# A change to a kernel

A Trainium2 kernel in Tile. Each change is traced through the code before it is run; then its result is given, and at the end why.

## The inputs

From the reference program:

~~~python
D_MODEL = 1024
BATCH = 1
SEQ = 1024
DEPTH = 2
N_MIXERS = 2
A_HEADS = 8
A_HEAD_DIM = 128
A_WIDTH = A_HEADS * A_HEAD_DIM
A_KV_LATENT = 256
IDX_HEADS = 8
IDX_DIM = 64
TOPK_MAX = 256
Q_BLOCK = 128
A_IN_COLS = A_WIDTH + A_KV_LATENT + IDX_HEADS * IDX_DIM + IDX_DIM + IDX_HEADS + A_WIDTH
B_HEADS = 4
B_WIDTH = 2 * D_MODEL
B_V_DIM = B_WIDTH // B_HEADS
B_QK_DIM = B_V_DIM // 2
B_QK_COLS = 2 * B_HEADS * B_QK_DIM
CONV_WIDTH = 4
CHUNK = 64
B_IN_COLS = B_QK_COLS + B_WIDTH + 2 * B_HEADS + B_WIDTH + B_WIDTH
N_A_LAYERS = (DEPTH + 1) // 2
N_B_LAYERS = DEPTH // 2
DEEPNORM_ALPHA = (2 * DEPTH) ** 0.25
DEEPNORM_BETA = (8 * DEPTH) ** -0.25
NORM_EPS = 1e-5
kernel_name = "dsa_mlstm_interleaved_deepnorm"
_drawn_inputs = setup_inputs
def setup_inputs(seed: int = 0) -> dict:
    key = jax.random.key(seed)
    ks = jax.random.split(key, 20)
    f32 = jnp.float32
    def nrm(k, shape, scale):
        return jax.random.normal(k, shape, f32) * scale
    nA, nB = N_A_LAYERS, N_B_LAYERS
    return {
        "x": nrm(ks[0], (BATCH, SEQ, D_MODEL), 1.0),
        "a_w_in": nrm(ks[1], (nA, D_MODEL, A_IN_COLS), D_MODEL ** -0.5),
        "a_kv_norm_g": 1.0 + nrm(ks[2], (nA, A_KV_LATENT), 0.02),
        "a_w_uk": nrm(ks[3], (nA, A_HEADS, A_HEAD_DIM, A_KV_LATENT), A_KV_LATENT ** -0.5),
        "a_w_uv": nrm(ks[4], (nA, A_HEADS, A_KV_LATENT, A_HEAD_DIM), A_KV_LATENT ** -0.5),
        "a_w_out": nrm(ks[5], (nA, A_WIDTH, D_MODEL), A_WIDTH ** -0.5 * DEEPNORM_BETA),
        "a_ln_g": 1.0 + nrm(ks[6], (nA, D_MODEL), 0.02),
        "a_ln_b": nrm(ks[7], (nA, D_MODEL), 0.02),
        "b_w_in": nrm(ks[8], (nB, D_MODEL, B_IN_COLS), D_MODEL ** -0.5),
        "b_i_bias": nrm(ks[9], (nB, B_HEADS), 0.1),
        "b_f_bias": jnp.linspace(3.0, 6.0, B_HEADS, dtype=f32)[None, :] + nrm(ks[10], (nB, B_HEADS), 0.1),
        "b_conv_w": nrm(ks[11], (nB, CONV_WIDTH, B_QK_COLS), CONV_WIDTH ** -0.5),
        "b_conv_b": nrm(ks[12], (nB, B_QK_COLS), 0.02),
        "b_head_norm_g": 1.0 + nrm(ks[13], (nB, B_HEADS, B_V_DIM), 0.02),
        "b_w_out": nrm(ks[14], (nB, B_WIDTH, D_MODEL), B_WIDTH ** -0.5 * DEEPNORM_BETA),
        "b_ln_g": 1.0 + nrm(ks[15], (nB, D_MODEL), 0.02),
        "b_ln_b": nrm(ks[16], (nB, D_MODEL), 0.02),
    }
def setup_inputs(seed=0):
    import zlib
    import numpy as np
    out = dict(_drawn_inputs(seed))
    spreads = {}
    factors = {'a_kv_norm_g': 8.0,
     'a_ln_g': 2.698,
     'b_i_bias': 200.0,
     'b_conv_b': 47.271,
     'b_head_norm_g': 85.546,
     'b_ln_g': 23.449,
     'b_ln_b': 23.425,
     'a_ln_b': 3.792}
    for name, (base, spread) in spreads.items():
        noise = np.random.default_rng([zlib.crc32(name.encode()), seed]).standard_normal(out[name].shape)
        drawn = base * np.exp(spread * noise) if base else spread * noise
        out[name] = __import__('jax').numpy.asarray(drawn.astype(out[name].dtype))
    for name, factor in factors.items():
        out[name] = (out[name] * factor).astype(out[name].dtype)
    return out
~~~

## The kernel

This version passes the check below. Parts that the changes do not touch are left out, as marked.

~~~python
from contextlib import ExitStack
import numpy as np
import concourse.bacc as bacc
import concourse.bass as bass
import concourse.tile as tile
from concourse import mybir
from concourse._compat import with_exitstack
from concourse.masks import make_identity
F32 = mybir.dt.float32
F32R = mybir.dt.float32r
BF16 = mybir.dt.bfloat16
I32 = mybir.dt.int32
AF = mybir.ActivationFunctionType
OP = mybir.AluOpType
T, D = 1024, 1024
NB = 8
EPS = 1e-5
ALPHA = float(4 ** 0.25)
KTOP = 256
A_H, A_HD, A_C = 8, 128, 256
I_H, I_D = 8, 64
B_H, B_QK, B_V = 4, 256, 512
BIG = 1e30
FILL = -1e38
@with_exitstack
def trunk(ctx, tc, I, out):
    nc = tc.nc
    PE, DVE, ACT, POOL, SP = nc.tensor, nc.vector, nc.scalar, nc.gpsimd, nc.sync
    consts = ctx.enter_context(tc.tile_pool(name="consts", bufs=1))
    dram = ctx.enter_context(tc.tile_pool(name="dram", bufs=1, space=bass.MemoryType.DRAM))
    ps = ctx.enter_context(tc.tile_pool(name="ps", bufs=1, space=bass.MemoryType.PSUM))
    xp = ctx.enter_context(tc.tile_pool(name="xp", bufs=16))
    wctx = ExitStack()
    wp = wctx.enter_context(tc.tile_pool(name="wp", bufs=3))
    def ps_a(name="pa"):
        return ps.tile([128, 512], F32, name=name, tag="a", bufs=4)
    def ps_y(name="py"):
        return ps.tile([128, 2, 512], F32, name=name, tag="y", bufs=2)
    def slab(name, dt=F32, shape=(128, 1024)):
        return xp.tile(list(shape), dt, name=name, tag="x", bufs=16)
    def f32(ap):
        return ap.bitcast(F32)
    def split_sb(src, h, l, eng=None):
        ACT.activation(h, src, AF.Copy)
        (eng or DVE).tensor_tensor(l, src, f32(h), op=OP.subtract)
    def mm3(o, sh, sl, mh, ml, start, stop):
        PE.matmul(o, lhsT=sh, rhs=mh, start=start, stop=False)
        PE.matmul(o, lhsT=sh, rhs=ml, start=False, stop=False)
        PE.matmul(o, lhsT=sl, rhs=mh, start=False, stop=stop)
    def load_w(src, shape, pool_l=False):
        st = wp.tile(list(shape), F32, name="w_st", tag="st", bufs=2)
        h = wp.tile(list(shape), F32R, name="w_h", tag="wh", bufs=3)
        l = wp.tile(list(shape), F32R, name="w_l", tag="wl", bufs=3)
        SP.dma_start(st[:], src)
        ACT.activation(h[:], st[:], AF.Copy)
        (POOL if pool_l else DVE).tensor_tensor(l[:], st[:], f32(h[:]), op=OP.subtract)
        return h, l
    ident = consts.tile([128, 128], F32, name="ident")
    make_identity(nc, ident)
    def rsqrt(x, n, pool, pre):
        t = pool.tile([128, n], I32, name=pre + "t", tag=pre + "t", bufs=2)
        y = pool.tile([128, n], F32, name=pre + "y", tag=pre + "y", bufs=2)
        u = pool.tile([128, n], F32, name=pre + "u", tag=pre + "u", bufs=2)
        DVE.tensor_scalar(t[:], x.bitcast(I32), 1, None, op0=OP.logical_shift_right)
        DVE.tensor_scalar(y[:].bitcast(I32), t[:], -1.0, 1597463007.0, op0=OP.mult, op1=OP.add)
        for i in range(3):
            DVE.tensor_tensor(u[:], y[:], y[:], op=OP.mult)
            DVE.scalar_tensor_tensor(u[:], u[:], -0.5, x, op0=OP.mult, op1=OP.mult)
            DVE.scalar_tensor_tensor(y[:], u[:], 1.5, y[:], op0=OP.add, op1=OP.mult)
        return y
    def rsqrt_act(x, pool, pre):
        y = pool.tile([128, 1], F32, name=pre + "y", tag=pre + "y", bufs=2)
        u = pool.tile([128, 1], F32, name=pre + "u", tag=pre + "u", bufs=2)
        ACT.activation(u[:], x, AF.Sqrt)
        DVE.reciprocal(y[:], u[:])
        DVE.tensor_tensor(u[:], y[:], y[:], op=OP.mult)
        DVE.scalar_tensor_tensor(u[:], u[:], -0.5, x, op0=OP.mult, op1=OP.mult)
        DVE.scalar_tensor_tensor(y[:], u[:], 1.5, y[:], op0=OP.add, op1=OP.mult)
        return y
    qctx = ExitStack()
    qp = qctx.enter_context(tc.tile_pool(name="qp", bufs=8, side="right"))
    actx = ExitStack()
    ap_ = actx.enter_context(tc.tile_pool(name="ap", bufs=1))
    z_dram = dram.tile([A_H, 128, 1024], F32, name="z_dram")
    xh_dram = dram.tile([NB, 128, 1024], F32, name="xh_dram")
    kv_g = consts.tile([128, 2], F32, name="kv_g")
# ... lines 87 to 90 left out
    def acc_view(c, hf, m):
        return yq[c][:m, hf, :] if c < 2 else aq[c - 2][hf][:m, :]
    zero = ap_.tile([128, 512], BF16, name="zero", tag="z", bufs=2)
# ... lines 94 to 96 left out
    for k in range(8):
        xs = ap_.tile([128, 1024], F32, name="xs", tag="p", bufs=4)
        st = wp.tile([128, 456], F32, name="w_st", tag="st", bufs=2)
        wh = wp.tile([128, 456], F32R, name="w_h", tag="wh", bufs=3)
        wl = wp.tile([128, 456], F32R, name="w_l", tag="wl", bufs=3)
        h, l = slab("xh", F32R), slab("xl", F32R)
        wcut, xcut = ((0, 128, 456), (0, 512, 1024)) if k == 0 else ((0, 456), (0, 1024))
        for i in range(len(wcut) - 1):
# ... lines 105 to 108 left out
            split_sb(xs[:, s], h[:, s], l[:, s])
        xh.append(h)
        xl.append(l)
        for c, hf in ([(c, hf) for hf in range(2) for c in range(4)] if k == 0 else
                      [(c, hf) for c in range(4) for hf in range(2)]):
# ... lines 114 to 117 left out
    def proj_T(src, pool_l=False):
        wh, wl = load_w(src, [128, 8, 128], pool_l)
        y = ps_y()
        for k in range(8):
            for hf in range(2):
                s = slice(hf * 512, hf * 512 + 512)
                mm3(y[:, hf, :], wh[:, k, :], wl[:, k, :], xh[k][:, s], xl[k][:, s], k == 0, k == 7)
        return y[:].rearrange("p a b -> p (a b)")
    qs = [qp.tile([128, 1024], F32R, name="qs", tag="q", bufs=8) for _ in range(8)]
    def stack_q(j, parts):
        for odd in range(2):
            q = qs[2 * j + odd]
            hp = slice(64, 128) if odd else slice(0, 64)
            lp = slice(0, 64) if odd else slice(64, 128)
            for src, t0, n in parts:
                o = slice(t0, t0 + n)
                ACT.activation(q[hp, o], src[hp], AF.Copy)
                DVE.tensor_tensor(q[lp, o], src[hp], f32(q[hp, o]), op=OP.subtract)
    KH = ap_.tile([128, 1024], F32R, name="KH", tag="c", bufs=4)
    KL = ap_.tile([128, 1024], F32R, name="KL", tag="c", bufs=4)
    wrow = ap_.tile([128, 1024], F32, name="wrow", tag="p", bufs=4)
# ... lines 139 to 152 left out
    wcol = consts.tile([128, 8, 8], F32, name="wcol")
# ... lines 154 to 157 left out
    nd = ap_.tile([128, 1024], F32, name="nd", tag="p", bufs=4)
    POOL.iota(nd[:], pattern=[[1, 1024]], base=-896, channel_multiplier=-1,
              allow_small_or_imprecise_dtypes=True)
    M = [ap_.tile([128, 128 * (b + 1)], F32, name=f"M{b}", tag=f"M{b}") for b in range(NB)]
# ... lines 162 to 166 left out
    def scores(b):
# ... lines 168 to 170 left out
        for ch in range(nch):
            o = slice(ch * w, ch * w + w)
            for h in range(8):
# ... lines 174 to 177 left out
                if h % 2 == 0:
                    r2 = ap_.tile([128, 2, 512], F32, name="r", tag="z", bufs=2)
                r = r2[:, h % 2, :]
                ACT.activation(r[:, :w], a[:, :w], AF.Relu)
                if h == 0:
                    DVE.tensor_scalar(M[b][:, o], r[:, :w], wcol[:, b, h:h + 1], None, op0=OP.mult)
                else:
                    DVE.scalar_tensor_tensor(M[b][:, o], r[:, :w], wcol[:, b, h:h + 1], M[b][:, o],
# ... lines 186 to 188 left out
    def z_unit(h):
        y = proj_T(I["w_z"][h], True)
        z = ap_.tile([128, 1024], F32, name="zs", tag="p", bufs=4)
        ACT.activation(z[:], y, AF.Silu)
        SP.dma_start(z_dram[h], z[:])
    sel_state = {}
    def sel_init(g, blocks, on_act):
        n = len(blocks)
        cand = ap_.tile([128, n], I32, name=f"cand{g}", tag=f"cand{g}")
        cnt = ap_.tile([128, n], F32, name=f"cnt{g}", tag=f"cnt{g}")
        t = ap_.tile([128, n], I32, name=f"selt{g}", tag=f"selt{g}")
        junk = ap_.tile([128, 1024], BF16, name="junk", tag="tl" if on_act else "th", bufs=4)
        POOL.memset(junk[:, 0:1], 0.0)
        DVE.memset(cand[:], 0)
        sel_state[g] = (blocks, on_act, cand, cnt, t, junk)
    def sel_step(g, bit):
        blocks, on_act, cand, cnt, t, junk = sel_state[g]
        for i, b in enumerate(blocks):
# ... lines 207 to 210 left out
            else:
                DVE.tensor_scalar(j, M[b][:], f32(cand[:, i:i + 1]), None, op0=OP.is_ge,
                                  op1=OP.add, accum_out=cnt[:, i:i + 1])
        if on_act:
# ... lines 215 to 218 left out
        if bit == 31:
            DVE.tensor_scalar(t[:], cnt[:], thr, -1.0, op0=OP.is_lt, op1=OP.mult)
            nxt = (1 << 30) - ((1 << 31) if on_act else 0)
            DVE.tensor_scalar(cand[:], t[:], nxt, None, op0=OP.bitwise_xor)
        else:
            nxt = (1 << (bit - 1)) if bit else (-(1 << 31) if on_act else 0)
# ... lines 225 to 227 left out
    def wide():
        return ap_.tile([128, 1024], F32, name="wide", tag="z", bufs=2)
    def sel_final(g):
# ... lines 231 to 233 left out
        gt = ap_.tile([128, n], F32, name=f"gt{g}", tag=f"cnt{g}")
        def count(thr, op):
            for i, b in enumerate(blocks):
                DVE.tensor_scalar(junk[:, :128 * (b + 1)], M[b][:], thr[:, i:i + 1], None,
                                  op0=op, op1=OP.add, accum_out=gt[:, i:i + 1])
        if on_act:
            nx = ap_.tile([128, n], F32, name=f"nx{g}", tag=f"nx{g}")
            pr = ap_.tile([128, n], I32, name=f"pr{g}", tag=f"pr{g}")
# ... lines 242 to 244 left out
            count(nx, OP.is_ge)
            DVE.tensor_scalar(pr[:], gt[:], KTOP - 0.5, None, op0=OP.is_ge)
            DVE.copy_predicated(v, pr[:], nx[:])
        count(v, OP.is_gt)
        need = ap_.tile([128, n], F32, name=f"need{g}", tag=f"selt{g}")
        DVE.tensor_scalar(need[:], gt[:], -1.0, float(KTOP), op0=OP.mult, op1=OP.add)
        for i, b in enumerate(blocks):
            w = 128 * (b + 1)
            eq, pf = (wide()[:, :w] for _ in range(2))
            DVE.tensor_scalar(eq, M[b][:], v[:, i:i + 1], None, op0=OP.is_equal)
            DVE.tensor_tensor_scan(pf, eq, eq, 0.0, op0=OP.add, op1=OP.bypass)
            DVE.scalar_tensor_tensor(eq, pf, need[:, i:i + 1], eq, op0=OP.is_le, op1=OP.mult)
            DVE.scalar_tensor_tensor(eq, M[b][:], v[:, i:i + 1], eq, op0=OP.is_le, op1=OP.subtract)
            DVE.scalar_tensor_tensor(M[b][:], eq, -BIG, nd[:, 896 - 128 * b:1024], op0=OP.mult,
                                     op1=OP.min)
    ckh = ckl = None
    ckf = []
    ckss = ap_.tile([128, 8], F32, name="ckss", tag="ckss")
    def ckv_a():
        w = [load_w(I["w_ckv"][i], [128, 4, 256], True) for i in range(2)]
        for tp in range(4):
            if tp % 2 == 0:
                ckf.append(ap_.tile([128, 4, 256], F32, name="ckf", tag="z", bufs=2))
# ... lines 268 to 279 left out
    def ckv_b():
        nonlocal ckh, ckl
        ckh = [ap_.tile([128, 1024], F32R, name="ckh", tag="c", bufs=4) for _ in range(2)]
        ckl = [ap_.tile([128, 1024], F32R, name="ckl", tag="c", bufs=4) for _ in range(2)]
        DVE.tensor_scalar(ckss[:], ckss[:], 1.0 / A_C, EPS, op0=OP.mult, op1=OP.add)
        rs = rsqrt(ckss[:], 8, ap_, "ck")
        for tb in range(8):
            cf = ckf[tb // 4][:, tb % 4, :]
            DVE.tensor_scalar(cf, cf, rs[:, tb:tb + 1], None, op0=OP.mult)
        for tp in range(4):
            at = ps_a("ckt")
# ... lines 291 to 295 left out
            for ct in range(2):
                src = at[:, ct * 256:ct * 256 + 256]
                ACT.activation(ckh[ct][:, o], src, AF.Copy, scale=kv_g[:, ct:ct + 1])
                DVE.scalar_tensor_tensor(ckl[ct][:, o], src, kv_g[:, ct:ct + 1], f32(ckh[ct][:, o]),
                                         op0=OP.mult, op1=OP.subtract)
    q = [None] * 8
    def q_unit(h):
        y = proj_T(I["w_q"][h], True)
        q[h] = qp.tile([128, 1024], F32, name="qf", tag="q", bufs=8)
        ACT.activation(q[h][:], y, AF.Copy, scale=float(A_HD ** -0.5 * 2.0 ** (h + 1)))
    kT, V, Vf, uw = {}, {}, {}, {}
    def load_u(p):
        uw[p] = load_w(I["w_ukv"][p], [128, 2, 2, 256])
# ... lines 309 to 322 left out
    def v_piece(p, i):
        uh, ul = uw[p]
        half, sp = divmod(i, 2)
        if sp == 0:
            V.setdefault(p, []).append((slab("vh", F32R, (128, 4, 256)),
                                        slab("vl", F32R, (128, 4, 256))))
        vh, vl = V[p][half]
        if i == 0:
            Vf[p] = ap_.tile([128, 4, 256], F32, name="vf", tag="z", bufs=2)
# ... lines 332 to 343 left out
    def q_split(h, eng=POOL):
        qh, ql = slab("qh", F32R), slab("ql", F32R)
        split_sb(q[h][:], qh[:], ql[:], eng)
        qsp[h] = (qh, ql)
    og = [None] * 8
    def z_load(h):
        og[h] = qp.tile([128, 1024], F32, name="og", tag="q", bufs=8)
        SP.dma_start(og[h][:], z_dram[h])
    PR = {}
    pcnt = []
    def soft(h, g):
# ... lines 355 to 357 left out
        P = []
        for b in (2 * g, 2 * g + 1):
# ... lines 360 to 368 left out
            i = len(pcnt) % 6
            pcnt.append(b)
            if i < 4:
                p = ap_.tile([128, 1024], F32, name="p", tag="p", bufs=4)
            else:
                p = wp.tile([128, 1024], F32, name="p", tag=("wh", "wl")[i - 4], bufs=3)
            pv = p[:, :n].rearrange("p (a b) -> p a b", a=nch)
            mx = ap_.tile([128, 1], F32, name="mx", tag="mx", bufs=4)
            sm = ap_.tile([128, 1], F32, name="sm", tag="sm", bufs=4)
# ... lines 378 to 382 left out
            DVE.reciprocal(sm[:], sm[:])
            (POOL if b in (4, 6, 7) else DVE).tensor_scalar(p[:, :n], p[:, :n], sm[:, 0:1], None, op0=OP.mult)
            P.append(p)
        PR[h, g] = P
    def attend(h, g):
        P = PR.pop((h, g))
# ... lines 389 to 391 left out
        for jp in range(g + 1):
# ... lines 393 to 401 left out
            th = ap_.tile([128, 512], F32R, name="pth", tag="th", bufs=4)
            tl = ap_.tile([128, 512], F32R, name="ptl", tag="tl", bufs=4)
# ... lines 404 to 406 left out
            if last:
                pf = ap_.tile([128, 128], F32, name="pf", tag="pf", bufs=3)
# ... lines 409 to 448 left out
    for p in range(1, 4):
        extra[8 * p - 5].append(lambda p=p: load_u(p))
        for i in range(4):
            extra[8 * p - 4 + i].append(lambda p=p, i=i: v_piece(p, i))
    soft(*steps[0])
    soft(*steps[1])
    for i, (h, g) in enumerate(steps):
# ... lines 456 to 458 left out
        for f in extra[i]:
            f()
    actx.close()
    x2ctx = ExitStack()
    x2p = x2ctx.enter_context(tc.tile_pool(name="x2p", bufs=16))
    lctx = ExitStack()
    lp = lctx.enter_context(tc.tile_pool(name="lp", bufs=1))
    lnA = consts.tile([128, 2, 8], F32, name="lnA")
    SP.dma_start(lnA[:], I["a_lnT"])
    W = []
    for k in range(8):
        st = wp.tile([128, 1024], F32, name="w_st", tag="st", bufs=2)
        SP.dma_start(st[:], I["a_w_out"][k])
        h, l = slab("woh", F32R), slab("wol", F32R)
        for n in (slice(0, 512), slice(512, 1024)):
            split_sb(st[:, n], h[:, n], l[:, n], POOL)
        W.append((h, l))
    def x2tile(name, dt=F32R):
        return x2p.tile([128, 4, 512], dt, name=name, tag="x2", bufs=8)
    X1 = [[(x2tile("x1h"), x2tile("x1l")) for _ in range(2)] for _ in range(2)]
    x1 = [[tuple(v[:, k % 4, :] for v in X1[k // 4][i]) for i in range(2)] for k in range(8)]
    def ln_stats(r, pool, pre):
        st = pool.tile([128, 2, 6], F32, name=pre + "st", tag=pre + "st", bufs=2)
        mv = pool.tile([128, 2], F32, name=pre + "mv", tag=pre + "mv", bufs=2)
        for i in range(2):
            DVE.bn_stats(st[:, i, :], r[:, i * 512:i * 512 + 512])
        DVE.bn_aggr(mv[:], st[:].rearrange("p a b -> p (a b)"))
        DVE.tensor_scalar(mv[:, 1:2], mv[:, 1:2], EPS, None, op0=OP.add)
        return mv, rsqrt_act(mv[:, 1:2], pool, pre + "r")
    for b in range(NB):
        t = slice(b * 128, b * 128 + 128)
        xr = lp.tile([128, 1024], F32, name="xr", tag="xr", bufs=1)
        SP.dma_start(xr[:], I["x"][t, :])
        oh = wp.tile([128, 8, 128], F32R, name="oh", tag="wh", bufs=3)
        ol = wp.tile([128, 8, 128], F32R, name="ol", tag="wl", bufs=3)
# ... lines 494 to 499 left out
                mm3(y[:, hf, :], oh[:, h, :], ol[:, h, :], W[h][0][:, n], W[h][1][:, n], h == 0, h == 7)
        r = lp.tile([128, 1024], F32, name="r", tag="r", bufs=2)
        DVE.scalar_tensor_tensor(r[:], xr[:], ALPHA, y[:].rearrange("p a b -> p (a b)"),
                                 op0=OP.mult, op1=OP.add)
        mv, rs = ln_stats(r, lp, "la")
        DVE.tensor_scalar(r[:], r[:], mv[:, 0:1], rs[:, 0:1], op0=OP.subtract, op1=OP.mult)
        SP.dma_start(xh_dram[b], r[:])
        for c4 in range(2):
            a = ps_a("xt")
            for c in range(4):
                PE.transpose(a[:, c * 128:c * 128 + 128], r[:, (c4 * 4 + c) * 128:(c4 * 4 + c) * 128 + 128],
                             ident[:])
            for c in range(4):
                k = c4 * 4 + c
                v = a[:, c * 128:c * 128 + 128]
                ACT.activation(v, v, AF.Identity, scale=lnA[:, 0, k:k + 1], bias=lnA[:, 1, k:k + 1])
            av = a[:].rearrange("p (c t) -> p c t", c=4)
            h, l = (v[:, :, (b % 4) * 128:(b % 4) * 128 + 128] for v in X1[c4][b // 4])
            ACT.activation(h, av, AF.Copy)
            DVE.tensor_tensor(l, av, f32(h), op=OP.subtract)
    lctx.close()
    qctx.close()
    vctx, bctx = ExitStack(), ExitStack()
    vb = vctx.enter_context(tc.tile_pool(name="vb", bufs=1, side="right"))
    bp = bctx.enter_context(tc.tile_pool(name="bp", bufs=1, side="right"))
    X_dram = dram.tile([B_H, NB, 128, 2312], F32, name="X_dram")
    qk_dram = dram.tile([B_H, 128, 4, 1024], F32, name="qk_dram")
    G_dram = dram.tile([B_H, NB, 128, 4, 128], F32, name="G_dram")
    D_dram = dram.tile([B_H, 128, 1024], F32, name="D_dram")
    row_dram = dram.tile([2, B_H, 1024], F32, name="row_dram")
    r_dram = dram.tile([NB, 128, 1024], F32, name="r_dram")
    dec_dram = dram.tile([2, B_H, NB], F32, name="dec_dram")
    conv_w = consts.tile([128, 16, 4], F32, name="conv_w")
    SP.dma_start(conv_w[:], I["conv_w"])
    conv_b = consts.tile([128, 16], F32, name="conv_b")
    SP.dma_start(conv_b[:], I["conv_b"])
    hn_g = consts.tile([128, 16], F32, name="hn_g")
    SP.dma_start(hn_g[:], I["hn_g"])
    bias = consts.tile([36, 1], F32, name="bias")
    SP.dma_start(bias[:], I["if_bias"])
    one_zero = consts.tile([128, 4], F32, name="one_zero")
    POOL.memset(one_zero[:, 0:1], 1.0)
    POOL.memset(one_zero[:, 1:4], 0.0)
    acol = consts.tile([128, NB, B_H], F32, name="acol")
    emcol = consts.tile([128, NB, B_H], F32, name="emcol")
    wscol = consts.tile([128, B_H, NB], F32, name="wscol")
    dec = consts.tile([128, B_H, NB], F32, name="dec")
    GC, GV = [], []
    def gates():
# ... lines 549 to 551 left out
        li = bp.tile([4, 1024], F32, name="li", tag="li")
        small = consts.tile([4, 2 * NB], F32, name="small")
        for i in range(2):
            ACT.activation(li[:, i * 512:i * 512 + 512], y[i][0:4], AF.Identity, bias=bias[0:4, 0:1])
        R = [bp.tile([36, 1024], F32, name=f"f{i}", tag=f"f{i}") for i in range(5)]
        F = [r[32:36, :] for r in R]
# ... lines 558 to 562 left out
        ACT.activation(e, e, AF.Exp, scale=-1.0)
        DVE.tensor_scalar(u, e, 1.0, None, op0=OP.add)
        DVE.tensor_scalar(d, u, 1.0, None, op0=OP.subtract)
        ACT.activation(u, u, AF.Ln)
        DVE.scalar_tensor_tensor(zz, d, 0.0, e, op0=OP.is_equal, op1=OP.mult)
        DVE.tensor_scalar(d, d, 1e-30, None, op0=OP.max)
        DVE.reciprocal(d, d)
        DVE.tensor_tensor(u, u, e, op=OP.mult)
        DVE.tensor_tensor(u, u, d, op=OP.mult)
        DVE.tensor_tensor(u, u, zz, op=OP.add)
        lf, m, b, A, keep = (r[0:4, :] for r in R)
        DVE.scalar_tensor_tensor(fx, fx, 0.0, u, op0=OP.min, op1=OP.subtract)
# ... lines 575 to 578 left out
        DVE.tensor_tensor_scan(b, keep, lf, 0.0, op0=OP.mult, op1=OP.add)
        DVE.tensor_tensor(A, m, b, op=OP.subtract)
# ... lines 581 to 585 left out
        DVE.tensor_tensor(g.rearrange("p (c t) -> p c t", c=NB), A.rearrange("p (c t) -> p c t", c=NB),
                          mprev[:, :, None].to_broadcast([4, NB, 128]), op=OP.subtract)
        ACT.activation(g, g, AF.Exp, scale=-1.0)
        ACT.activation(m, m, AF.Exp, scale=-1.0)
# ... lines 590 to 597 left out
    def gate_cols():
# ... lines 599 to 605 left out
        DVE.tensor_copy(emcol[:], a[:, 32:64].rearrange("p (c h) -> p c h", c=NB))
        for t_, i in ((dec, 0), (wscol, 1)):
            SP.dma_start(t_[:].rearrange("p h c -> p (h c)"),
                         dec_dram[i].rearrange("h c -> (h c)").partition_broadcast(128))
        DVE.tensor_tensor(wscol[:], acol[:].rearrange("p c h -> p h c"), wscol[:], op=OP.subtract)
        ACT.activation(wscol[:], wscol[:], AF.Exp)
    def gate_tables():
        for h in range(B_H):
            Ab = ci_tile("Ab", F32)
            SP.dma_start(Ab[:], row_dram[0, h].partition_broadcast(128))
            Av = Ab[:].rearrange("p (c t) -> p c t", c=NB)
            POOL.affine_select(Av, Av, pattern=[[0, NB], [1, 128]], compare_op=OP.is_ge, fill=BIG, base=0,
                               channel_multiplier=-1)
            for c in range(NB):
                ACT.activation(Av[:, c, :], Av[:, c, :], AF.Exp, scale=-1.0, bias=acol[:, c, h:h + 1])
            SP.dma_start(D_dram[h], Ab[:])
    XH, XL, XK, XP, XN = 512, 1412, 516, 772, 900
    VE = [(vb.tile([128, 2, 258], F32R, name=f"vh{i}", tag=f"vh{i}"),
           vb.tile([128, 2, 258], F32R, name=f"vl{i}", tag=f"vl{i}")) for i in range(2)]
# ... lines 625 to 628 left out
    def v_unit(c0, c1, on_slabs):
# ... lines 630 to 633 left out
        for i in range(8 // g):
            st = wp.tile([128, g, n], F32, name="v_st", tag="st", bufs=2)
            SP.dma_start(st[:], I["w_vg"][:, g * i:g * i + g, c0:c1])
            if i < 3 and not on_slabs:
                wh = wp.tile([128, g, n], F32R, name="v_h", tag="wh", bufs=3)
                wl = wp.tile([128, g, n], F32R, name="v_l", tag="wl", bufs=3)
# ... lines 640 to 645 left out
        if nv < n:
            G = slab("G", F32, (128, NB, 36))
            GC.append(G)
            POOL.memset(G[:, :, 4:32], 0.0)
        h, j0 = divmod(c0, 512)
# ... lines 651 to 671 left out
    TT = {}
    XT = []
    def right_factors(j):
        b1 = bp.tile([128, 2, 512], F32, name="b1", tag="b1")
        b2 = bp.tile([128, 2, 512], F32, name="b2", tag="b2")
        for b_, k in ((b1, j), (b2, 4 + j)):
            for i in range(2):
                h, l = x1[k][i]
                DVE.tensor_tensor(b_[:, i], f32(h[:]), f32(l[:]), op=OP.add)
        f = bp.tile([128, 2, 512], F32, name="tf", tag="tf")
        DVE.tensor_tensor(f[:, 0], b1[:, 1], b1[:, 0], op=OP.subtract)
# ... lines 683 to 694 left out
    def v_unit7(h):
        A = {n: (4 * (i % 2), (h + i // 2) * 512) for i, n in enumerate(("A11", "A12", "A21", "A22"))}
        u, u3 = x2tile("u", F32), x2tile("u3", F32)
        kept = {}
        def load(n, j):
            if (n, j) in kept:
                return kept[n, j]
            k, c = A[n]
            t = wp.tile([128, 2, 512], F32, name="f_st", tag="st", bufs=2)
            SP.dma_start(t[:], I["w_vg"][:, k + 2 * j:k + 2 * j + 2, c:c + 512])
            return t
        def factor(j, first, *more, keep=None):
            t = load(first, j)
            for op, n in more:
                o = vs.tile([128, 2, 512], F32, name=keep, tag=keep, bufs=2) if keep else t
                DVE.tensor_tensor(o[:], t[:], load(n, j)[:], op=op)
                t = o
            if keep:
                kept[keep, j] = t
            wh = wp.tile([128, 2, 512], F32R, name="f_h", tag="wh", bufs=3)
            wl = wp.tile([128, 2, 512], F32R, name="f_l", tag="wl", bufs=3)
            split_sb(t[:], wh[:], wl[:])
            return wh, wl
        def put(i, tb, a, p):
            c = sa.tile([128, 512], F32, name="c", tag="u", bufs=3)
            DVE.tensor_tensor(c[:], a, p, op=OP.add)
            vh, vl = VE[tb % 2]
            cv = c[:].rearrange("p (j n) -> p j n", j=2)
            ACT.activation(vh[:, :, 0:256], cv, AF.Copy)
            DVE.tensor_tensor(vl[:, :, 0:256], cv, f32(vh[:, :, 0:256]), op=OP.subtract)
            for o, v in ((XH, vh), (XL, vl)):
                SP.dma_start(X_dram[h + i, tb, :, o:o + XK], f32(v[:].rearrange("p j n -> p (j n)")))
        def p1(tb, p):
            ACT.activation(u[:, tb], p, AF.Copy)
        def p2(tb, p):
            put(0, tb, u[:, tb], p)
        def p6(tb, p):
            DVE.tensor_tensor(u[:, tb], u[:, tb], p, op=OP.add)
        def p7(tb, p):
            DVE.tensor_tensor(u3[:, tb], u[:, tb], p, op=OP.add)
        def p4(tb, p):
            put(1, tb, u3[:, tb], p)
        def p5(tb, p):
            put(1, 4 + tb, u3[:, tb], p)
            DVE.tensor_tensor(u[:, tb], u[:, tb], p, op=OP.add)
        def p3(tb, p):
            put(0, 4 + tb, u[:, tb], p)
        add, sub = OP.add, OP.subtract
        for n, (right, done, left) in enumerate((
# ... lines 744 to 751 left out
            for j in range(2):
                if right == "T2":
                    t = load("A21", j)
                    kept["S1", j] = s1 = vs.tile([128, 2, 512], F32, name="S1", tag="S1", bufs=2)
                    DVE.tensor_tensor(s1[:], t[:], load("A22", j)[:], op=add)
                wh, wl = factor(j, *left, keep="S2" if right == "T2" else None)
                for tb in range(4):
                    t = slice(tb * 128, tb * 128 + 128)
# ... lines 760 to 764 left out
    class Pair:
        def __init__(self, src, i, n, out, post):
            self.src, self.i, self.n, self.out, self.post = src, i, n, out, post
            self.spare = []
        def prep0(self):
            S = [128, 2, 512]
            s1, s2 = (wp.tile(S, F32, name="p_st", tag="st", bufs=2) for _ in range(2))
            for s, i in ((s1, self.i), (s2, self.i + 1)):
                SP.dma_start(s[:].rearrange("p a b -> p (a b)"), self.src[i].rearrange("p k c -> p (k c)"))
            self.s, self.L = (s1, s2), {}
            self.group(s1[:], "A11", "A12")
        def group(self, src, a, b):
            S = [128, 2, 512]
            g = (wp.tile(S, F32R, name="p_h", tag="wh", bufs=3),
                 wp.tile(S, F32R, name="p_l", tag="wl", bufs=3))
            split_sb(src, g[0][:], g[1][:])
            self.L[a], self.L[b] = (g, 0), (g, 1)
        def prep1(self):
            s1, s2 = self.s
            f = self.f = sa.tile([128, 3, 512], F32, name="p_f", tag="pf")
            DVE.tensor_tensor(f[:, 1], s2[:, 0], s2[:, 1], op=OP.add)
            DVE.tensor_tensor(f[:, 0], f[:, 1], s1[:, 0], op=OP.subtract)
            self.group(f[:, 0:2], "S2", "S1")
            DVE.tensor_tensor(s2[:, 0], s1[:, 0], s2[:, 0], op=OP.subtract)
            DVE.tensor_tensor(f[:, 2], s1[:, 1], f[:, 0], op=OP.subtract)
        def prep2(self):
            self.group(self.s[1][:], "S3", "A22")
        def prep3(self):
            g3 = (sa.tile([128, 512], F32R, name="p_h3", tag="h3"),
                  sa.tile([128, 512], F32R, name="p_l3", tag="l3"))
            split_sb(self.f[:, 2], g3[0][:], g3[1][:])
            self.L["S4"] = (g3, None)
        def product(self, o, left, right):
            g, e = self.L[left]
            h, l = ((x[:] if e is None else x[:, e]) for x in g)
            for k in range(4):
                c = slice(k * 128, k * 128 + 128)
                mm3(o, h[:, c], l[:, c], *TT[right, k], k == 0, k == 3)
            return o
        def plus(self, u, p):
            t = self.tile("u", 3)
            DVE.tensor_tensor(t, u, p, op=OP.add)
            return t
        def tile(self, tag, bufs):
            if self.spare:
                return self.spare.pop(0)
            return sa.tile([128, 512], F32, name=tag, tag=tag, bufs=bufs)[:]
        def last(self, between):
            R = [row_tile("u") for _ in range(2)]
# ... lines 814 to 825 left out
        def s1(self):
            p = self.product(ps_a("p1")[:], "A11", "B11")
            self.u1 = self.tile("u", 3)
            ACT.activation(self.u1, p, AF.Copy)
        def s2(self):
            self.out(0, 0, self.u1, self.product(ps_a("p2")[:], "A12", "B21"))
        def s6(self):
            self.u2 = self.plus(self.u1, self.product(ps_a("p6")[:], "S2", "T2"))
        def s5(self):
            self.y = ps_y("ys")
            self.product(self.y[:, 0], "S1", "T1")
        def s7(self):
            self.u3 = self.plus(self.u2, self.product(ps_a("p7")[:], "S3", "T3"))
            self.out(1, 1, self.u3, self.y[:, 0])
        def s4(self):
            self.out(1, 0, self.u3, self.product(ps_a("p4")[:], "A22", "T4"))
        def s3(self, post=True):
            u = self.u2
            DVE.tensor_tensor(u, u, self.product(self.y[:, 1], "S4", "B22"), op=OP.add)
            self.out(0, 1, u, self.y[:, 0])
            if post:
                self.post()
    def row_tile(name):
        return sp.tile([128, 1024], F32, name=name, tag="y", bufs=5)
    SG = {}
    def o_pair(h, i, n):
        t = SG[h, i] = []
        def out(r, c, a, p):
            if not t:
                t.extend([row_tile("sg"), row_tile("sg")])
            d = t[r][:, c * 512:c * 512 + 512]
            DVE.tensor_tensor(d, a, p, op=OP.add)
            ACT.activation(d, d, AF.Sigmoid)
        return Pair(I["w_o"], 4 * h + 2 * i, n, out, lambda: None)
    def z_pair(h, i, n):
        def out(r, c, a, p):
            t = SG[h, i]
            vt = 2 * i + r
            d = t[r][:, c * 512:c * 512 + 512]
            z = pair.tile("z", 1)
            DVE.tensor_tensor(z, a, p, op=OP.add)
            ACT.activation(z, z, AF.Silu)
            DVE.scalar_tensor_tensor(d, z, hn_g[:, 4 * h + vt:4 * h + vt + 1], d,
                                     op0=OP.mult, op1=OP.mult)
        def post():
            for r, t in enumerate(SG.pop((h, i))):
                SP.dma_start(G_dram[h][:, :, 2 * i + r, :].rearrange("c p t -> p c t"),
                             t[:].rearrange("p (c t) -> p c t", c=NB))
        pair = Pair(I["w_z1"], 4 * h + 2 * i, n, out, post)
        return pair
    def qk_pair(h, i, n):
        t = []
        def out(r, c, a, p):
            if not t:
                t.extend([row_tile("yq"), row_tile("yq")])
            DVE.tensor_tensor(t[r][:, c * 512:c * 512 + 512], a, p, op=OP.add)
        def post():
            for r, y in enumerate(t):
                w = 4 * h + 2 * i + r
                acc = row_tile("acc")
                ACT.activation(acc[:], y[:], AF.Identity, scale=conv_w[:, w, 3:4], bias=conv_b[:, w:w + 1])
                for j in range(1, 4):
                    DVE.scalar_tensor_tensor(acc[:, j:], y[:, 0:1024 - j], conv_w[:, w, 3 - j:4 - j],
                                             acc[:, j:], op0=OP.mult, op1=OP.add)
                ACT.activation(acc[:], acc[:], AF.Silu)
                SP.dma_start(qk_dram[h][:, 2 * i + r, :], acc[:])
        return Pair(I["w_qk"], 4 * h + 2 * i, n, out, post)
    class ChunkInputs:
        def __init__(self, h, g):
            self.h, self.g = h, g
        def load(self):
            h, o = self.h, slice(self.g * 512, self.g * 512 + 512)
            qk, e = x2tile("cqk", F32), x2tile("ce", F32)
            self.qk = [qk[:, i, :] for i in range(4)]
            self.Dt, self.gb, self.ph, self.pl = (e[:, i, :] for i in range(4))
            SP.dma_start(qk[:, 2:4, :], qk_dram[h][:, 2:4, o])
            SP.dma_start(qk[:, 0:2, :], qk_dram[h][:, 0:2, o])
            SP.dma_start(self.Dt, D_dram[h][:, o])
            SP.dma_start(self.gb, row_dram[1, h, o].partition_broadcast(128))
        def put(self, o, n, c0, nc_, t):
            SP.dma_start(X_dram[self.h][c0:c0 + nc_, :, o:o + n].rearrange("c p t -> p c t"),
                         f32(t).rearrange("p (c t) -> p c t", c=nc_))
# ... lines 908 to 942 left out
    def load_w2(k, st, h, l):
        SP.dma_start(st[:], I["b_w_out"][k])
        split_sb(st[:], h[:], l[:])
        return h, l
# ... lines 947 to 956 left out
    v_unit(1536, 1792, False)
    bctx.close()
    actx, sctx = ExitStack(), ExitStack()
    sa = actx.enter_context(tc.tile_pool(name="sa", bufs=1))
    vs = vctx.enter_context(tc.tile_pool(name="vs", bufs=1, side="right"))
    v_unit7(0)
    vctx.close()
    sp = sctx.enter_context(tc.tile_pool(name="sp", bufs=1, side="right"))
    def ci_tile(name, dt):
        return sp.tile([128, 1024], dt, name=name, tag="ci", bufs=2)
    order = ctx.enter_context(ExitStack())
    order.enter_context(tc.manual_schedule(engines={PE.engine}))
    qk = [(qk_pair, h, i) for h in range(B_H) for i in range(2)]
    oz = [[(f, h, i) for f in (o_pair, z_pair)] for h in range(B_H) for i in range(2)]
    todo = qk[:3] + oz[0] + qk[3:5] + oz[1] + qk[5:7] + oz[2] + qk[7:] + sum(oz[3:], [])
    pairs = [f(h, i, n) for n, (f, h, i) in enumerate(todo)]
    units = {n: ChunkInputs(u // 2, u % 2) for u, n in enumerate((3, 4, 7, 8, 11, 12, 15, 17))}
    staged = {}
    def w2_stage(k, st):
        staged[k] = st
        SP.dma_start(st, I["b_w_out"][k])
    def w2_split(k):
        W2[k] = slab("wo2", F32R), slab("wo2", F32R)
        split_sb(staged.pop(k), *(v[:] for v in W2[k]))
    p = pairs[0]
    for f in (p.prep0, p.prep1, p.prep2, p.prep3, p.s1, p.s2):
        f()
    for n, p in enumerate(pairs[:-1]):
        q = pairs[n + 1]
        u = units.get(n)
        if n + 1 in units:
# ... lines 988 to 1002 left out
        if u:
            u.scores()
        if q != pairs[-1]:
            q.s1()
        if u:
            u.keys(0)
        p.s4()
        q.prep2()
        if q != pairs[-1]:
            q.s2()
        if u:
# ... lines 1014 to 1016 left out
    ST, IN = {}, {}
    def views(q, hi, lo, G):
        qs = [q[:, i * 128:i * 128 + 128] for i in range(4)] if q is not None else None
        k = [v[:, XK + i * 128:XK + i * 128 + 128] for v in (hi, lo) for i in range(2)]
        p = [v[:, XP:XP + 128] for v in (hi, lo)]
        vh, vl = (v[:, 0:XK].rearrange("p (j n) -> p j n", j=2) for v in (hi, lo))
        return qs, k, p, vh, vl, G
    order.close()
    seam = ctx.enter_context(ExitStack())
    seam.enter_context(tc.manual_schedule(engines={e.engine for e in (PE, ACT, DVE, SP)}))
    X0 = {}
    def between(i):
        if i == 0:
            for h in range(2):
                X0[h] = slab("X0", F32R), slab("X0", F32R)
                for v, o in zip(X0[h], (XH, XL)):
                    SP.dma_start(f32(v[:, 0:XN]), X_dram[h, 0, :, o:o + XN])
        if i < 2:
            w2_split(2 * i)
            w2_split(2 * i + 1)
    w2_stage(6, row_tile("w2_st")[:])
    pairs[-1].last(between)
    actx.close()
    x2ctx.close()
    wctx.close()
    mp = ctx.enter_context(tc.tile_pool(name="mp", bufs=1))
    def m_load(h, c):
        if (h, c) in ((0, 0), (1, 0)):
            q, v = None, X0[h]
        else:
            X = mp.tile([128, XL + XN], F32R, name="X", tag="X", bufs=3)
            o = 0 if c else XH
            SP.dma_start(f32(X[:, o:]), X_dram[h, c][:, o:])
            q, v = X[:, 0:XH], (X[:, XH:XH + XN], X[:, XL:XL + XN])
        G = mp.tile([128, 512], F32, name="sG", tag="sG", bufs=4)
        SP.dma_start(G[:], G_dram[h, c].rearrange("p v t -> p (v t)"))
        IN[h, c] = views(q, *v, G)
    def next_loads(s):
        if s + 1 < len(steps):
            hp1, c1 = steps[s + 1]
            for h in (2 * hp1, 2 * hp1 + 1):
                m_load(h, c1)
    steps = [(hp, c) for hp in range(2) for c in range(NB)]
    next_loads(0)
    pairs[-1].post()
    next_loads(-1)
    lnt = [mp.tile([128, 1024], F32, name=n, tag=n) for n in ("ga", "ba")]
    def lnt_load():
        for t_, n in zip(lnt, ("a_ln_g", "a_ln_b")):
            SP.dma_start(t_[:], I[n].partition_broadcast(128))
            DVE.tensor_scalar(t_[:], t_[:], ALPHA, None, op0=OP.mult)
    def s4(name):
        return mp.tile([128, 1024], F32, name=name, tag="s4", bufs=3)
    def w2m():
        return ep.tile([128, 1024], F32R, name="wo2", tag="w2", bufs=8)
    def m_num(h, c, hr, ss):
        q, _, p, vh, vl, _ = IN[h, c]
# ... lines 1074 to 1084 left out
    def m_update(h, c):
# ... lines 1086 to 1088 left out
        if c == 0:
            ST[h] = (mp.tile([128, 2, 2, 258], F32, name="Cf", tag="Cf", bufs=2),
                     mp.tile([128, 2, 2, 258], F32R, name="Ch", tag="Ch", bufs=2),
                     mp.tile([128, 2, 2, 258], F32R, name="Cl", tag="Cl", bufs=2))
# ... lines 1093 to 1103 left out
    def m_den(hp, c, hr, ss):
        den = mp.tile([128, 2], F32, name="den", tag="den", bufs=2)
        dn = hr[:, :, 0, 256]
        DVE.tensor_tensor(den[:], dn, emcol[:, c, 2 * hp:2 * hp + 2], op=OP.max)
        DVE.scalar_tensor_tensor(den[:], dn, -1.0, den[:], op0=OP.mult, op1=OP.max)
        DVE.scalar_tensor_tensor(den[:], den[:], EPS * B_V, den[:], op0=OP.mult, op1=OP.mult)
        DVE.tensor_tensor(den[:], den[:], ss[:], op=OP.add)
        DVE.tensor_scalar(den[:], den[:], 1.0 / B_V, None, op0=OP.mult)
        rs = rsqrt(den[:], 2, mp, "mr")
        for e in range(2):
            ACT.activation(hr[:, e, :, 0:256], hr[:, e, :, 0:256], AF.Copy, scale=rs[:, e:e + 1])
    def m_tail(h, c, hr):
        G = IN.pop((h, c))[5]
        e = h % 2
        at = ps_a("hT")
        for vt in range(4):
            PE.transpose(at[:, vt * 128:vt * 128 + 128],
                         hr[:, e, vt // 2, (vt % 2) * 128:(vt % 2) * 128 + 128], ident[:])
        hT = mp.tile([128, 512], F32, name="hT", tag="hT", bufs=1)
        DVE.tensor_tensor(hT[:], at[:], G[:], op=OP.mult)
        oh = mp.tile([128, 512], F32R, name="oh", tag="oh", bufs=2)
        ol = mp.tile([128, 512], F32R, name="ol", tag="ol", bufs=2)
        split_sb(hT[:], oh[:], ol[:])
        return oh, ol
    def out_mm(y, s, hp, O, ks):
        for k in ks:
            oh, ol = O[k // 4]
            c = slice((k % 4) * 128, (k % 4) * 128 + 128)
            w = W2[8 * hp + k]
            mm3(y[:, :s.stop - s.start], oh[:, c], ol[:, c], w[0][:, s], w[1][:, s], k == 0, k == 7)
    class Out:
        def __init__(self, hp, b, O):
            self.hp, self.b, self.O = hp, b, O
            cuts = (0, 512, 768, 1024) if hp and b == NB - 1 else (0, 512, 1024)
            self.parts = [slice(cuts[i], cuts[i + 1]) for i in range(len(cuts) - 1)]
            self.r = s4("r")
            SP.dma_start(self.r[:], (r_dram if hp else xh_dram)[b])
            if not hp:
                for t_, op in zip(lnt, (OP.mult, OP.add)):
                    DVE.tensor_tensor(self.r[:], self.r[:], t_[:], op=op)
            else:
                self.st = mp.tile([128, 4, 6], F32, name="fst", tag="fst", bufs=2)
            self.y = {}
        def mm(self, i, ks):
            if i not in self.y:
                self.y[i] = ps_a("yo")
            out_mm(self.y[i], self.parts[i], self.hp, self.O, ks)
            if ks[-1] == 7:
                s, r = self.parts[i], self.r
                DVE.tensor_tensor(r[:, s], r[:, s], self.y[i][:, :s.stop - s.start], op=OP.add)
                if self.hp:
                    for j in range(s.start // 256, s.stop // 256):
                        DVE.bn_stats(self.st[:, j, :], r[:, j * 256:j * 256 + 256])
        def end(self):
            b, r = self.b, self.r
            if not self.hp:
                SP.dma_start(r_dram[b], r[:])
                return
            mv = mp.tile([128, 2], F32, name="fmv", tag="fmv", bufs=2)
            DVE.bn_aggr(mv[:], self.st[:].rearrange("p a b -> p (a b)"))
            DVE.tensor_scalar(mv[:, 1:2], mv[:, 1:2], EPS, None, op0=OP.add)
            rs = rsqrt_act(mv[:, 1:2], mp, "fr")
            for s in self.parts:
                DVE.scalar_tensor_tensor(r[:, s], r[:, s], mv[:, 0:1], lnc[0][:, s], op0=OP.subtract,
                                         op1=OP.mult)
            for s in self.parts:
                DVE.scalar_tensor_tensor(r[:, s], r[:, s], rs[:, 0:1], lnc[1][:, s], op0=OP.mult, op1=OP.add)
                SP.dma_start(out[b * 128:b * 128 + 128, s], r[:, s])
    lnc = []
    prev = None
    K8 = list(range(8))
    for s, (hp, c) in enumerate(steps):
        A, Bh = 2 * hp, 2 * hp + 1
        hr = mp.tile([128, 2, 2, 258], F32, name="hr", tag="hr", bufs=2)
        ss = mp.tile([128, 2], F32, name="mss", tag="mss", bufs=2)
        m_num(A, c, hr, ss)
        m_num(Bh, c, hr, ss)
        late = s == NB + 1
        if prev and not late:
            prev.mm(0, K8)
        if s == 0:
            for k in (4, 5):
                w2_split(k)
        m_update(A, c)
        if prev and not late:
            prev.mm(1, K8[:4])
        m_update(Bh, c)
        if s:
            next_loads(s)
        else:
            w2_split(6)
            sctx.close()
            ep = ctx.enter_context(tc.tile_pool(name="ep", bufs=1, side="right"))
            w2_stage(7, s4("w2_st")[:])
        m_den(hp, c, hr, ss)
        if prev:
            if late:
                prev.mm(0, K8)
                prev.mm(1, K8[:4])
            prev.mm(1, K8[4:])
            prev.end()
        O = [m_tail(h, c, hr) for h in (A, Bh)]
        if s == 0:
            w2_split(7)
            seam.close()
            order.enter_context(tc.manual_schedule(engines={PE.engine}))
            lnt_load()
        prev = Out(hp, c, O)
        if 1 <= s < 5:
            W2[7 + s] = load_w2(7 + s, s4("w2_st"), w2m(), w2m())
        if s == NB:
            for k in range(12, 16):
                W2[k] = load_w2(k, s4("w2_st"), slab("wo2", F32R), slab("wo2", F32R))
            for n, tg in (("b_ln_g", "ga"), ("b_ln_b", "ba")):
                t_ = mp.tile([128, 1024], F32, name=n, tag=tg)
                SP.dma_start(t_[:], I[n].partition_broadcast(128))
                lnc.append(t_)
    for i in range(len(prev.parts)):
        prev.mm(i, K8)
    prev.end()
    order.close()
def pack(inp):
    a = {}
# ... lines 1227 to 1234 left out
    def colT(m):
        n = m.shape[1] // 128
        return c(m.reshape(8, 128, n, 128).transpose(2, 1, 0, 3))
    a["w_idx1"] = colT(wqi[:, 384:])[0]
# ... lines 1239 to 1245 left out
    a["a_w_out"] = c(g["a_w_out"][0].reshape(8, 128, 1024))
    a["a_lnT"] = c(np.stack([g["a_ln_g"][0].reshape(8, 128).T, g["a_ln_b"][0].reshape(8, 128).T], axis=1))
    wqk, wv, wig, wfg, wo, wz1 = np.split(g["b_w_in"][0], np.cumsum([2048, 2048, 4, 4, 2048]), axis=1)
    def perm(m):
        n = m.shape[0]
        return m.reshape(n, 2, 4, 256).transpose(0, 2, 1, 3).reshape(n, 2048)
    a["w_qk"] = colT(perm(wqk))
# ... lines 1253 to 1255 left out
    pad = np.zeros(28, np.float32)
    a["if_bias"] = c(np.concatenate([g["b_i_bias"][0], pad, g["b_f_bias"][0]])[:, None])
    a["conv_w"] = c(perm(g["b_conv_w"][0]).reshape(4, 16, 128).transpose(2, 1, 0))
    a["conv_b"] = c(perm(g["b_conv_b"]).reshape(16, 128).T)
    a["hn_g"] = c(g["b_head_norm_g"][0].reshape(16, 128).T)
    a["b_w_out"] = c(g["b_w_out"][0].reshape(16, 128, 1024))
    for n in ("a_ln_g", "a_ln_b", "b_ln_g", "b_ln_b"):
        a[n] = c(g[n][0])
    return a
def kernel(**inputs):
    from concourse.bass_utils import run_bass_kernel_spmd
    nc = bacc.Bacc("TRN2", target_bir_lowering=False, num_devices=1)
    arrays, I = {}, {}
    for name, a in pack(inputs).items():
        arrays[f"in_{name}_dram"] = a
        I[name] = nc.dram_tensor(f"in_{name}_dram", a.shape, mybir.dt.from_np(a.dtype),
                                 kind="ExternalInput").ap()
    out = nc.dram_tensor("out_0_dram", (1, T, D), F32, kind="ExternalOutput").ap()
# ... lines 1274 to 1278 left out
~~~

## The check

Each version is built for the chip and then run in the instruction-level simulator with its race detector on. The run must end, and the outputs must be finite and agree with the reference within bounds. A version can fail by a data race, a semaphore race, a deadlock, NaN or inf, wrong values, a read of memory that it has not written, or a refusal by the build. The simulator fills memory that was never written with NaN and refuses most reads of bytes that still belong to an earlier tile. Tile gives a tile its slot at its first write; tiles of one tag take their slots in the order in which the code first writes them, while other ready work may be reordered; a deadlock over slots is found when the kernel is built.

## Change 1, to the kernel above

~~~diff
--- before.py
+++ after.py
@@ -69,8 +69,9 @@
             DVE.scalar_tensor_tensor(y[:], u[:], 1.5, y[:], op0=OP.add, op1=OP.mult)
         return y
     def rsqrt_act(x, pool, pre):
-        y = pool.tile([128, 1], F32, name=pre + "y", tag=pre + "y", bufs=2)
-        u = pool.tile([128, 1], F32, name=pre + "u", tag=pre + "u", bufs=2)
+        n = x.shape[1]
+        y = pool.tile([128, n], F32, name=pre + "y", tag=pre + "y", bufs=2)
+        u = pool.tile([128, n], F32, name=pre + "u", tag=pre + "u", bufs=2)
         ACT.activation(u[:], x, AF.Sqrt)
         DVE.reciprocal(y[:], u[:])
         DVE.tensor_tensor(u[:], y[:], y[:], op=OP.mult)
@@ -465,6 +466,12 @@
     lp = lctx.enter_context(tc.tile_pool(name="lp", bufs=1))
     lnA = consts.tile([128, 2, 8], F32, name="lnA")
     SP.dma_start(lnA[:], I["a_lnT"])
+    lnt = []
+    for n in ("a_ln_g", "a_ln_b"):
+        t_ = lp.tile([128, 1024], F32, name=n, tag=n)
+        SP.dma_start(t_[:], I[n].partition_broadcast(128))
+        DVE.tensor_scalar(t_[:], t_[:], ALPHA, None, op0=OP.mult)
+        lnt.append(t_)
     W = []
     for k in range(8):
         st = wp.tile([128, 1024], F32, name="w_st", tag="st", bufs=2)
@@ -503,7 +510,6 @@
                                  op0=OP.mult, op1=OP.add)
         mv, rs = ln_stats(r, lp, "la")
         DVE.tensor_scalar(r[:], r[:], mv[:, 0:1], rs[:, 0:1], op0=OP.subtract, op1=OP.mult)
-        SP.dma_start(xh_dram[b], r[:])
         for c4 in range(2):
             a = ps_a("xt")
             for c in range(4):
@@ -517,6 +523,9 @@
             h, l = (v[:, :, (b % 4) * 128:(b % 4) * 128 + 128] for v in X1[c4][b // 4])
             ACT.activation(h, av, AF.Copy)
             DVE.tensor_tensor(l, av, f32(h), op=OP.subtract)
+        for t_, op in zip(lnt, (OP.mult, OP.add)):
+            DVE.tensor_tensor(r[:], r[:], t_[:], op=op)
+        SP.dma_start(xh_dram[b], r[:])
     lctx.close()
     qctx.close()
     vctx, bctx = ExitStack(), ExitStack()
@@ -1058,13 +1067,7 @@
                 m_load(h, c1)
     steps = [(hp, c) for hp in range(2) for c in range(NB)]
     next_loads(0)
-    pairs[-1].post()
     next_loads(-1)
-    lnt = [mp.tile([128, 1024], F32, name=n, tag=n) for n in ("ga", "ba")]
-    def lnt_load():
-        for t_, n in zip(lnt, ("a_ln_g", "a_ln_b")):
-            SP.dma_start(t_[:], I[n].partition_broadcast(128))
-            DVE.tensor_scalar(t_[:], t_[:], ALPHA, None, op0=OP.mult)
     def s4(name):
         return mp.tile([128, 1024], F32, name=name, tag="s4", bufs=3)
     def w2m():
@@ -1109,7 +1112,7 @@
         DVE.scalar_tensor_tensor(den[:], den[:], EPS * B_V, den[:], op0=OP.mult, op1=OP.mult)
         DVE.tensor_tensor(den[:], den[:], ss[:], op=OP.add)
         DVE.tensor_scalar(den[:], den[:], 1.0 / B_V, None, op0=OP.mult)
-        rs = rsqrt(den[:], 2, mp, "mr")
+        rs = rsqrt_act(den[:], mp, "mr")
         for e in range(2):
             ACT.activation(hr[:, e, :, 0:256], hr[:, e, :, 0:256], AF.Copy, scale=rs[:, e:e + 1])
     def m_tail(h, c, hr):
@@ -1138,10 +1141,7 @@
             self.parts = [slice(cuts[i], cuts[i + 1]) for i in range(len(cuts) - 1)]
             self.r = s4("r")
             SP.dma_start(self.r[:], (r_dram if hp else xh_dram)[b])
-            if not hp:
-                for t_, op in zip(lnt, (OP.mult, OP.add)):
-                    DVE.tensor_tensor(self.r[:], self.r[:], t_[:], op=op)
-            else:
+            if hp:
                 self.st = mp.tile([128, 4, 6], F32, name="fst", tag="fst", bufs=2)
             self.y = {}
         def mm(self, i, ks):
@@ -1192,8 +1192,6 @@
             next_loads(s)
         else:
             w2_split(6)
-            sctx.close()
-            ep = ctx.enter_context(tc.tile_pool(name="ep", bufs=1, side="right"))
             w2_stage(7, s4("w2_st")[:])
         m_den(hp, c, hr, ss)
         if prev:
@@ -1205,17 +1203,20 @@
         O = [m_tail(h, c, hr) for h in (A, Bh)]
         if s == 0:
             w2_split(7)
+        prev = Out(hp, c, O)
+        if s == 0:
+            pairs[-1].post()
+            sctx.close()
+            ep = ctx.enter_context(tc.tile_pool(name="ep", bufs=1, side="right"))
             seam.close()
             order.enter_context(tc.manual_schedule(engines={PE.engine}))
-            lnt_load()
-        prev = Out(hp, c, O)
         if 1 <= s < 5:
             W2[7 + s] = load_w2(7 + s, s4("w2_st"), w2m(), w2m())
         if s == NB:
             for k in range(12, 16):
                 W2[k] = load_w2(k, s4("w2_st"), slab("wo2", F32R), slab("wo2", F32R))
             for n, tg in (("b_ln_g", "ga"), ("b_ln_b", "ba")):
-                t_ = mp.tile([128, 1024], F32, name=n, tag=tg)
+                t_ = mp.tile([128, 1024], F32, name=n, tag=tg, bufs=1)
                 SP.dma_start(t_[:], I[n].partition_broadcast(128))
                 lnc.append(t_)
     for i in range(len(prev.parts)):
~~~

### Trace

1. The diff, hunk by hunk.
- `rsqrt_act`: `y` and `u` widen from `[128, 1]` to `[128, n]`, with `n = x.shape[1]`.
- Before `W`: two `[128, 1024]` F32 tiles enter `lp` under tags `a_ln_g` and `a_ln_b`, each loaded by SP and scaled by `ALPHA` on DVE.
- Block loop: `SP.dma_start(xh_dram[b], r[:])` moves behind the transposes and two new DVE operations on `r`.
- After `next_loads(0)`: `pairs[-1].post()`, the `mp` list `lnt` (tags `ga`, `ba`) and `lnt_load` go.
- `m_den`: `rsqrt` becomes `rsqrt_act`, pool `mp`, tags `mry`, `mru`.
- `Out.__init__`: the `lnt` arithmetic goes.
- s == 0: `post`, `sctx.close()` and the opening of `ep` move behind `Out(hp, c, O)`.
- s == NB: tags `ga`, `ba` get an explicit `bufs=1`.

2. `rsqrt_act` widths. `ln_stats` and `Out.end` pass `mv[:, 1:2]`, so n = 1 and nothing changes there. `m_den` passes `den[:]`, `[128, 2]`, so n = 2. `ACT.activation(u[:], x, AF.Sqrt)` reads SBUF and writes SBUF, and the DVE lines take equal `[128, 2]` shapes. `rs[:, e:e + 1]` for e = 0, 1 is a legal per-partition scale. Both columns are written before `ACT.activation(hr...)` reads them.

3. Is the sqrt form precise enough? The Trainium skill's ScalarE page measures sqrt at up to 58 ULP on [1,2) and warns of a loose budget. A relative error near 1e-5 in y is squared by the Newton line `DVE.scalar_tensor_tensor(y[:], u[:], 1.5, y[:], ...)`, which leaves rounding-level error. The precision question closes there.

4. The moved LayerNorm affine. Formerly `Out` computed `r * (g*ALPHA) + b*ALPHA` on the value loaded from `xh_dram[b]`. Now the same two operations run before the store. The transposes read `r` first in program order, so DVE's in-place multiply is a write after PE's read, and Tile tracks that dependency. The x1 values therefore still come from the normalised `r`, with `lnA` applied in PSUM. `xh_dram` in the printed lines is read only by `Out` with hp = 0, for b = 0 to 7, so no printed reader expects the unscaled value. The arithmetic agrees.

5. Order in the block loop. `r` has `bufs=2`: block 0 takes slot 0, block 1 slot 1, block 2 slot 0 again after the store of block 0. The later store only lengthens the life. Block 7 stores before `lctx.close()` in program order. No slot cycle arises, because the store waits on DVE and DVE waits on transposes of the same block.

6. Does `lp` still fit with the two new tiles? Each new tile is 1024 × 4 = 4096 bytes per partition, so 8192 bytes are added. The pools open at that point must be listed.
- `xp`: 16 slots of 4096 bytes, 65536. The loop over `W` fills all 16 with `woh` and `wol`.
- `wp`: tags `st` 2, `wh` 3, `wl` 3, at least 4096 each, 32768. It closes only at `wctx.close()` much later.
- `qp`: `bufs=8` of 4096, 32768. `qctx.close()` comes after `lctx.close()`, so it is open.
- `x2p`: tag `x2`, `bufs=8`, tile `[128, 4, 512]` F32R = 8192, 65536. `X1` makes exactly 8 of them.
- `ap_` is closed by `actx.close()` and counts nothing.
- `lp` before: `xr` 4096, `r` 2 × 4096 = 8192, together 12288, plus small statistics tiles.
- `consts` so far: `ident` 512, `wcol` 256, `lnA` 64, `kv_g` 32, about 864 or more.

7. The sum in bytes. 65536 + 32768 + 32768 + 65536 = 196608. With the old `lp` 12288 it is 208896, and with consts 209760; the small `la*` tiles (`last`, `lamv`, `lary`, `laru`, two each) add about 320, giving 210080. With the new 8192 it is 218272. The Trainium skill's SBUF page gives 224 KiB active less 16 KiB of descriptor scratch, about 208 KiB usable = 212992. The old total fits with 2912 bytes over; the new one exceeds by 5280.

8. Is 208 KiB the limit that this kernel really lives under? A second phase of the passing version tests the accounting. Before the last pair finishes, the open pools are `xp` 65536, `wp` 32768, `x2p` 65536, `sa` (tag `u` 3 × 2048, `pf` 6144, `h3` and `l3` 4096, `z` 2048 = 18432) and `sp` (`y` 5 × 4096, `ci` 2 × 4096 = 28672). That makes 210944. Consts by then: 512 + 32 + 256 + 64 + 256 + 64 + 64 + 32 + 32 + 4 × 128 + 64 = 1888. The total is 212832, just within the about 208 KiB. The method of counting agrees with a passing phase and that phase sits close to the limit. It does not prove that more is refused, but nothing in the code uses more.

9. Could any listed pool be smaller at the `lp` stage? `qp` was filled by eight `qs` tiles under `bufs=8`, later by `qf` and `og`; `oh` and `ol` in the loop are built while `qctx` is open. `x2p` holds X1, live beyond the loop. Distinct tags `a_ln_g` and `a_ln_b` share with nothing in `lp`. The left-out lines 494 to 499 can only add. The excess stands.

10. `pairs[-1].post()` moved. The last pair is `z_pair` for h = 3, i = 1, and post stores into `G_dram[3]`. `m_load` for head 3 first occurs in `next_loads(7)`, steps[8] = (1, 0), at s = 7, long after s = 0. The SG tiles are in `sp`, which now closes after post, so the source stays owned.

11. `ep` and `sp`. `w2_split(6)` reads the `row_tile` stage before the close. `w2m()` is first called at s = 1, after `ep` exists. `w2_stage(7, s4(...))` and `Out`'s `s4("r")` use two of three `s4` slots. No cycle appears in the printed lines; `last` is partly left out and unneeded here.

12. Tags `ga` and `ba`. With the old list gone, the first writes are the `b_ln_g`, `b_ln_b` DMAs at s = NB. `lnc` is read only by hp = 1 blocks, whose first `end` is later than that append. Every byte is written first.

13. Weighing. The data flow, the ordering of `post`, and the new sqrt all close. The space total in `lp` does not: 218272 bytes against 212992, met while the build allocates, on every schedule. The forecast is that the build refuses the kernel for lack of SBUF space. The remaining doubt is whether the allocator's limit is exactly the one stated.

Verdict before the run: the build refuses it (chance of passing: 10 in 100).

### Result

The version was refused by the build.

~~~text
ValueError: Not enough space for pool "lp" with 20.3125 kb per partition, max_allocated=0 in MemoryType.SB. There was 14 kb per partition left
  Pool allocated at kernel.py:466
  line 1276, in kernel: trunk(tc, I, out[0])
~~~

## Trying a fix

Steps 6 and 7 found this: pool "lp" asks 20.3125 kb where 14 kb is left, 6.3125 kb too much; the two `lnt` tiles are 8 kb. They need other space: the two `st` slots of `wp`, idle in the printed block loop once `W` is split.

~~~diff
--- before.py
+++ after.py
@@ -467,10 +467,4 @@
     lnA = consts.tile([128, 2, 8], F32, name="lnA")
     SP.dma_start(lnA[:], I["a_lnT"])
-    lnt = []
-    for n in ("a_ln_g", "a_ln_b"):
-        t_ = lp.tile([128, 1024], F32, name=n, tag=n)
-        SP.dma_start(t_[:], I[n].partition_broadcast(128))
-        DVE.tensor_scalar(t_[:], t_[:], ALPHA, None, op0=OP.mult)
-        lnt.append(t_)
     W = []
     for k in range(8):
@@ -481,4 +475,10 @@
             split_sb(st[:, n], h[:, n], l[:, n], POOL)
         W.append((h, l))
+    lnt = []
+    for n in ("a_ln_g", "a_ln_b"):
+        t_ = wp.tile([128, 1024], F32, name=n, tag="st", bufs=2)
+        SP.dma_start(t_[:], I[n].partition_broadcast(128))
+        DVE.tensor_scalar(t_[:], t_[:], ALPHA, None, op0=OP.mult)
+        lnt.append(t_)
     def x2tile(name, dt=F32R):
         return x2p.tile([128, 4, 512], dt, name=name, tag="x2", bufs=8)
~~~

`lp` falls by 8 kb to 12.3125 kb, under the 14 kb left, and `wp` keeps its size. The new tiles wait for the last two `w_st` stages; the next `st` tiles wait for block 7's multiply and add. A deadlock needs an `st` tile inside the loop, in left-out lines 494 to 499, where none is likely. A fault hidden in the moved `post` or `sctx.close()` is the remaining risk, and it is small. Chance of passing: 88 in 100.

The patched version passed the check.

The run confirms that the build accepts the smaller `lp` and that no slot deadlock arises; the patched version was not run on a chip. The patch cures the shortage and keeps the affine before the store. It gives up early reuse of the `st` slots, which stay taken until block 7's last read. That the left-out lines 494 to 499 make no `st` tile was a guess. Tiles in `mp`, with the affine back in `Out`, would be another place.

## Why change 1 failed

The space rule decides the case: by the Trainium skill's SBUF page, a partition has a fixed size, of which about 208 KiB is usable. Every SBUF pool open at one time shares that amount, and here each distinct tag adds its own slots. Before the change, the scaled `lnt` tiles were made in `mp`, opened after `qctx`, `x2ctx` and `wctx` had closed, so they never lived beside `qp`, `x2p`, `wp` or `lp`.

On a chip. The build refuses this version, so no program exists and nothing reaches a chip.

The trace in hindsight. The verdict was right. Steps 6 and 7 decided it, through the 8192 bytes added to `lp`. Step 7 has two false amounts: "fits with 2912 bytes over" should be 14336 − 12608 = 1728, and "exceeds by 5280" should be 20800 − 14336 = 6464. Both are off by 1184, so against the limit of 212992 that the step takes, its totals 210080 and 218272 are too low by as much, and step 13 repeats 218272. Of that, 1024 is the gap between step 6's 864 bytes of consts and step 8's 1888, if the whole pool counts from its opening; the last 160 have no printed source. Step 8's "nothing in the code uses more" was a guess, since several tile-making parts are left out. The message gives the space left and not the limit, so the doubt in step 13 about the exact limit stays open. The moved affine, the moved `post` and the `rsqrt_act` in `m_den` remain in the patched version, which passed.

To carry over. When a change adds tiles to a pool, add that pool's slots in bytes, small tiles padded, to those of every pool open at the same time, and compare the largest such sum with the usable SBUF per partition.
